# A change to a kernel

A Trainium2 kernel in raw Bass. Each change is traced through the code before it is run; then its result is given, and at the end why.

## The inputs

From the reference program:

~~~python
D_MODEL = 1024
BATCH = 1
SEQ = 1024
DEPTH = 1
D_SSM = D_MODEL
SSM_GROUP = 16
N_SSM_GROUPS = D_SSM // SSM_GROUP
SSM_STATE = 64
DT_MIN = 1e-3
DT_MAX = 1e-1
D_CONV = D_MODEL
CONV_WIDTH = 31
D_FF = ((8 * D_MODEL // 3 + 127) // 128) * 128
FFN_RESIDUAL_SCALE = 0.5
D_IN_PROJ = D_SSM + 2 * D_CONV + 2 * D_MODEL
RMS_EPS = 1e-6
LN_EPS = 1e-5
kernel_name = "macaron_s5_conformer_gated_hybrid"
~~~

The reference program's inputs, by name, type and shape:

~~~text
x: float32 [1, 1024, 1024]
norm_ffn1_g: float32 [1, 1024]
w_ffn1_up: float32 [1, 1024, 5632]
w_ffn1_down: float32 [1, 2816, 1024]
norm_mix_g: float32 [1, 1024]
w_in: float32 [1, 1024, 5120]
ssm_a_re: float32 [1, 64, 64]
ssm_a_im: float32 [1, 64, 64]
ssm_log_dt: float32 [1, 64]
ssm_b_re: float32 [1, 64, 64, 16]
ssm_b_im: float32 [1, 64, 64, 16]
ssm_c_re: float32 [1, 64, 16, 64]
ssm_c_im: float32 [1, 64, 16, 64]
ssm_d: float32 [1, 1024]
w_ssm_glu: float32 [1, 1024, 2048]
conv_dw_w: float32 [1, 31, 1, 1024]
conv_dw_b: float32 [1, 1024]
conv_ln_g: float32 [1, 1024]
conv_ln_b: float32 [1, 1024]
w_conv_pw: float32 [1, 1024, 1024]
w_out: float32 [1, 1024, 1024]
norm_ffn2_g: float32 [1, 1024]
w_ffn2_up: float32 [1, 1024, 5632]
w_ffn2_down: float32 [1, 2816, 1024]
norm_final_g: float32 [1024]
~~~

## The kernel

This version passes the check below. Parts that the changes do not touch are left out, as marked.

~~~python
from collections import namedtuple
from contextlib import ExitStack
import math
import numpy as np
import concourse.bass as bass
from concourse import mybir
from concourse.alu_op_type import AluOpType as ALU
F32 = mybir.dt.float32
F32R = mybir.dt.float32r
I32 = mybir.dt.int32
ACT = mybir.ActivationFunctionType
P = 128
D = 1024
L = 1024
KT = D // P
DFF = ((8 * D // 3 + 127) // 128) * 128
FT = DFF // P
FI = FT // 2
HW = 512
J = 8
C = L // J
SG = 16
NS = 64
NG = D // SG
GQ = P // SG
PR = GQ // 2
NP = NG // 2
# ... lines 28 to 31 left out
LN_EPS = 1e-5
GELU_A = 0.044715
# ... lines 34 to 44 stand in the diff
ORD = (1, 5, 2, 6, 3, 7, 4)
# ... lines 46 to 51 stand in the diff
    return g * 2 + (i + UBASE[S]), g + (i + UBASE[S]) // 2, i % 2
def number(p):
    return p if isinstance(p, int) else p[0] * 2 + p[1]
def after(p, n):
    return p + n if isinstance(p, int) else (p[0], p[1] + n)
def step_at(S, p, t):
    g, i = t if isinstance(t, tuple) else (0, t)
    z = S.z0 + p * S.steps + i
    return g * 4 + z, g + z // RING, z % RING
# ... lines 61 to 66 left out
T_ALL = T_M8 + PR
# ... lines 68 to 79 left out
        self.sem, self.n = sem, 0
# ... lines 81 to 84 left out
def build(nc, x, norm_ffn1_g, w_ffn1_up, w_ffn1_down, norm_mix_g, w_in, ssm_a_re, ssm_a_im, ssm_log_dt,
# ... lines 86 to 95 left out
    def sem(name):
        return ctx.enter_context(nc.semaphore(name))
    def sems(name, n):
        return [sem(f"{name}{i}") for i in range(n)]
    def scratch(name, shape):
        return nc.dram_tensor(name, shape, F32).ap()
# ... lines 102 to 107 stand in the diff
    d_y = scratch("d_y", [P, L])
    d_gelu = scratch("d_gelu", [KT, P, L])
    d_conv = scratch("d_conv", [KT, P, L])
    d_ga = scratch("d_ga", [KT, P, L])
    d_gb = scratch("d_gb", [KT, P, L])
    d_ma = scratch("d_ma", [KT, P, L])
    XT = sb("XT", [P, KT, L])
# ... lines 115 to 124 left out
    G = [sb(f"G{h}", [P, HW]) for h in range(2)]
    TAB = sb("TAB", [P, T_ALL])
    RT = sb("RT", [P, 2, PR, P])
    S = sb("S", [P, 2, PR, C + 1])
    TMP = sb("TMP", [P, 3, HW])
# ... lines 130 to 132 left out
    s167b = over("Alo", 3 * 4 * HW, "s167b", [P, HW])[:, :]
# ... lines 134 to 151 left out
    rt = RT[:, :, :, :].rearrange("p a b c -> p (a b c)")
    sf = S[:, :, :, :].rearrange("p a b c -> p (a b c)")
# ... lines 154 to 165 left out
    small4 = tf[:, Q0:Q0 + 2 * PR * 32].rearrange("p (a r c) -> p a r c", a=2, c=32)
    assert Q0 + 2 * PR * 32 <= 3 * HW
    tok = sb("tok", [P, 5, J])
    frfi = sb("frfi", [P, 2, NP])
# ... lines 170 to 177 left out
    NB = len(glb)
    GBB = [TAB[:, L:2 * L], TAB[:, 2 * L:3 * L]]
    MAB = [rt, tf[:, 0:L]]
    SQ4 = [nrm[:, i, :] for i in range(4)]
    LS = [rt[:, 0:HW], rt[:, HW:L]]
    af, alf = [b[:, :, :].rearrange("p s n -> p (s n)") for b in (Ahi, Alo)]
    df, dlf = [b[:, :, :].rearrange("p s n -> p (s n)") for b in (Dhi, Dlo)]
    at4 = lambda flat, i: flat[:, i * HW:(i + 1) * HW]
    def raw_d(S, i):
        if S is FFN1:
# ... lines 188 to 198 stand in the diff
    whi = {x: at4(a, i) for x, (a, b, i) in SLOT.items()}
    wlo = {x: at4(b, i) for x, (a, b, i) in SLOT.items()}
    RAW = [[Wraw[:, s, 4 * kh:4 * kh + 4, :].rearrange("p k n -> p (k n)") for s in range(2) for kh in range(2)],
           [XT[:, 4 + s, kh * HW:(kh + 1) * HW] for s in range(2) for kh in range(2)]]
# ... lines 203 to 212 left out
    junk = G[0][:, :]
    def xo(S, h, j):
        return XT[:, j if S is FFN1 else 4 * h + j, :]
    def xn(name, h, j):
        return XT[:, {"nf1": 4 * h + j, "nmx": 4 * h + j, "nf2": j}[name], :]
    GF = tf[:, 0:D]
    dwn = TAB[0:TAPS, 0:D]
# ... lines 220 to 226 stand in the diff
    R_PW = R_GLU + KT
    R_FFN2 = R_PW + KT // 2
    R_END = R_FFN2 + N2
    w_raw, w_hi, w_lo = sem("w_raw"), sem("w_hi"), sem("w_lo")
    d_raw, d_hi, d_lo = sem("d_raw"), sem("d_hi"), sem("d_lo")
    gu_full, gu_free = sems("gu_full", 2), sems("gu_free", 2)
    g_ready = sems("g_ready", 2)
    const = sem("const")
# ... lines 235 to 237 left out
    gain_ld, gain_tr = sem("gain_ld"), sem("gain_tr")
    rd_raw, ra_raw = sems("rd_raw", RING), sems("ra_raw", RING)
    rd_hi, rd_lo, ra_hi, ra_lo = sem("rd_hi"), sem("rd_lo"), sem("ra_hi"), sem("ra_lo")
    act_saved = sems("act_saved", 2)
    rw = [sems(f"rw{b}", 2) for b in range(2)]
    u_add, u_hi, u_lo, u_prod, u_c = sem("u_add"), sem("u_hi"), sem("u_lo"), sem("u_prod"), sem("u_c")
# ... lines 244 to 257 stand in the diff
    def norm_at(name, key, value):
        return norm[key], NORM_BASE[name][key] + value
    FIN_STEPS = 12
    RS_STEPS = {"nf1": 11, "nmx": 12, "nf2": 12}
    GAIN = {"nf1": 0, "nmx": 1, "nf2": 2}
    m = {k: sem("m_" + k) for k in (
# ... lines 264 to 268 left out
    b_ = {k: sem("b_" + k) for k in (
        "gl_hi gl_lo ga_ld t p_hi p_lo gb_ld m m2 m_hi m_lo fin_ld fin_sq fin_chain fin_g fin_out fin_out6").split()}
# ... lines 271 to 275 left out
    hs = [slice(0, HW), slice(HW, L)]
    f32 = lambda ap: ap.bitcast(F32)
    BANKS = [PD, PUf]
# ... lines 279 to 282 left out
    def wait(eng, sem_, value):
        if not isinstance(value, int) or value > 0:
            eng.wait_ge(sem_, value)
# ... lines 286 to 290 left out
    def proj_phase(eng, S, p, step, behind={}):
        def one(t):
            step(S, p, t)
            if t in behind:
                behind[t]()
        for t in range(RING):
            one(t)
        last = RING
        if S.steps > 2 * RING:
            last = 12 if p == 2 else 20
            with eng.Fori(1, last // RING) as g:
                for i in range(RING):
                    step(S, p, (g, i))
        for t in range(last, S.steps):
            one(t)
    @block.sync
    def _(sp):
        for j in range(4):
            sp.dma_start(XT[:, j, :], x_rows[j]).then_inc(x_ld[j], 16)
        def load_pair(src, col0, col1, raw_free):
# ... lines 311 to 313 left out
            sp.dma_start(Wraw[:, 1], src[:, :, bass.ds(col1, P)]).then_inc(w_raw, 16)
        def load_unit(dst, src, raw_free):
# ... lines 316 to 318 left out
            sp.dma_start(dst, src).then_inc(d_raw, 16)
        def rows_of(w, t, n):
            return w[t * n:(t + 1) * n] if isinstance(t, int) else w[bass.ds(t[0] * (RING * n) + t[1] * n, n)]
# ... lines 322 to 328 stand in the diff
            sp.dma_start(raw_d(S, slot), rows_of(w, t, P)[:, hs[dh]]).then_inc(rd_raw[slot], 16)
            if S.a0 is not None:
                if S is not FFN1 or p or t not in range(RING):
                    sp.wait_ge(ra_lo, n - (S.z0 - S.a0 + RING - 1))
# ... lines 333 to 338 stand in the diff
        def store_rows(S, h, dst):
            for j in range(4):
                sp.wait_ge(x_add, 4 * (S.p0 + 2 * h + 1) + j + 1)
                sp.dma_start(dst[4 * h + j], xo(S, h, j)).then_inc(x_st, 16)
        def load_blocks(S, up, p):
            q, turn, b = pair_at(S, p)
# ... lines 345 to 398 left out
        def mix_first():
            sp.wait_ge(u_lo, 7 * NSP)
            mix_pair(0, 0)
            sp.wait_ge(u_c, 7 * NSP)
            mix_unit(0)
# ... lines 404 to 410 stand in the diff
            sp.wait_ge(*norm_at("nmx", "tr", KT))
            load_rows(FFN1, 1, x_rows)
        for p in range(4):
            proj_phase(sp, FFN1, p, load_step if p else first_steps,
# ... lines 415 to 436 left out
        def mix_loads(q, first, last):
# ... lines 438 to 458 left out
            src = d_u.rearrange("(g i) (j c) -> j i g c", g=GQ, j=J)
# ... lines 460 to 557 left out
        def residuals():
            sp.wait_ge(b_["m_lo"], 2 * KT)
            for h in range(2):
                load_rows(OUTP, h, d_x)
        for p in range(4):
            proj_phase(sp, OUTP, p, lambda S, p, t: None if p == 0 and t < RING else load_step(S, p, t),
# ... lines 564 to 576 stand in the diff
                if j == 6:
                    sp.wait_ge(b_["fin_out6"], 1)
# ... lines 579 to 587 stand in the diff
        sp.wait_ge(m["y_saved"], 16 * J * KT)
    @block.gpsimd
    def _(pool):
        g = nc.gpsimd
        g.memset(ones[:, :], 1.0 / D).then_inc(const, 1)
# ... lines 593 to 597 left out
        def step(ins):
            nonlocal n
            ins.then_inc(tab_chain, 1)
            n += 1
            pool.wait_ge(tab_chain, n)
# ... lines 603 to 608 left out
        for dst, src in small:
# ... lines 610 to 626 left out
        def slot(i, e=8):
# ... lines 628 to 649 left out
        one = lambda ap: ap.unsqueeze(1)
# ... lines 651 to 694 left out
        def par_powers():
# ... lines 696 to 702 left out
            for w in (1, 2, 4):
# ... lines 704 to 706 left out
                t1, t2 = slot(0, w), slot(1, w)
# ... lines 708 to 713 left out
        def par_den():
            pool.wait_ge(par_in, 1)
            pool.wait_ge(dw_in, 1)
            ar1, ai1 = one(a_re), one(a_im)
# ... lines 718 to 724 stand in the diff
            t1, t2 = slot(1, 1), slot(2, 1)
            step(g.tensor_scalar(nr, PW[:, 0, 1:2], -1.0, None, ALU.add))
            pool.wait_ge(par_rec, 1)
            step(g.tensor_tensor(t1, nr, ar1, ALU.mult))
# ... lines 729 to 759 left out
        for e in range(5):
            w = 2 ** e
            c1, s1 = [EE[:, a, e, :].unsqueeze(2).to_broadcast([P, NP, w]) for a in range(2)]
            t1 = TAB[:, 0:NP * w].rearrange("p (r c) -> p r c", c=w)
# ... lines 764 to 769 left out
            step(g.tensor_tensor(t1, c0, s1, ALU.mult))
            step(g.tensor_tensor(s2, s2, t1, ALU.add))
        pool.dma_start(d_small, cs32).then_inc(small_saved, 16)
# ... lines 773 to 779 stand in the diff
                return [view[:, a].rearrange("p r (t i) -> p r t i", i=SG) for a in range(2)]
            def wide(src, nt):
                return [src[:, a, r4, :].unsqueeze(2).to_broadcast([P, PR, nt, SG]) for a in range(2)]
            ba, ca = table(BA), table(CA)
            bw, cw = wide(Bb, J), wide(CT, J + 1)
            wait(pool, ba_saved, q * 16)
            wait(pool, ca_saved, q * 16)
# ... lines 787 to 793 left out
            pool.dma_start(d_tab[q, :, 0:T_CAR], TAB[:, 0:T_CAR]).then_inc(ba_saved, 16)
            wait(pool, rot_saved, q * 16)
# ... lines 796 to 799 left out
            step(g.tensor_tensor(ca[1], pw_[1][0], cw[1], ALU.mult))
            step(g.tensor_tensor(sc9, pw_[1][1], cw[0], ALU.mult))
# ... lines 802 to 808 stand in the diff
            for e in (5, 6):
                w = 2 ** e
                c1, s1 = [EE[:, a, e, r4].unsqueeze(2).to_broadcast([P, PR, w]) for a in range(2)]
                t1 = Bsc[:, 0:PR * w].rearrange("p (r c) -> p r c", c=w)
# ... lines 813 to 818 left out
                step(g.tensor_tensor(t1, c0, s1, ALU.mult))
                step(g.tensor_tensor(s2, s2, t1, ALU.add))
            pool.dma_start(d_tab[q, :, T_COS:T_ALL], TAB[:, T_COS:T_ALL]).then_inc(rot_saved, 16)
# ... lines 822 to 843 stand in the diff
        pe.wait_ge(const, 3)
        def turn(name, h, kq):
            pe.wait_ge(*norm_at(name, "xn", 4 * (h + 1)))
            banks = turn_banks(name, h, kq)
            if name == "nf1":
                if (h, kq) != (0, 0):
                    pe.wait_ge(vec_in, 1)
                wait(pe, *norm_at(name, "lo", (8 + 4 * kq) * h))
# ... lines 852 to 881 left out
        def proj_step(S, p, t, js=range(4), done=True):
            n, turn_, slot = step_at(S, p, t)
            h = p // 2
            first, last = t in (0,) if isinstance(t, int) else False, isinstance(t, int) and t == S.steps - 1
            pe.wait_ge(rd_lo, n + 1)
            if S.a0 is not None:
                pe.wait_ge(ra_lo, n + (S.a0 - S.z0 + 1))
            for j in js:
                o_ = BANKS[p % 2][j][:, :]
                if S.a0 is None:
                    hi, lo = [b[:, t, h * HW + j * P:h * HW + (j + 1) * P] for b in (Hhi, Hlo)]
                else:
                    hi, lo = [at4(b, slot)[:, j * P:(j + 1) * P] for b in (af, alf)]
                if first:
                    bank_wait(S, p, j)
                mm(o_, hi, at4(df, slot), start=first, stop=False)
                mm(o_, hi, at4(dlf, slot), start=False, stop=False)
                mm_last = mm(o_, lo, at4(df, slot), start=False, stop=last)
                if last:
                    mm_last.then_inc(dn_full, 1)
            if done and not last:
# ... lines 903 to 912 stand in the diff
                    pe.wait_ge(gu_free[0], R_FFN2)
# ... lines 914 to 920 stand in the diff
                pe.wait_ge(gu_free[1], R_FFN2)
# ... lines 922 to 942 stand in the diff
        def pair_waits(r, h):
            if h == 0:
                pe.wait_ge(w_lo, r + 1)
            wait(pe, gu_free[h], r)
        def pair_tiles(r, s, h, ready, ks, behind={}):
# ... lines 948 to 966 left out
        def plain_half(r0, r, h, ready, behind={}):
# ... lines 968 to 1007 left out
        def fast_ffn(S, r0, name, between=lambda: None):
# ... lines 1009 to 1045 left out
        def kernel_of_chunk(q):
# ... lines 1047 to 1049 left out
            for g2 in range(2):
                at = slice(NS * g2, NS * g2 + NS)
# ... lines 1052 to 1056 left out
        def mix(q, first, end=False):
# ... lines 1058 to 1085 left out
            for g in range(GQ):
                at = slice(NS * (g % 2), NS * (g % 2) + NS)
# ... lines 1088 to 1097 left out
        def glu(i, behind=({},) * 4):
# ... lines 1099 to 1121 left out
            for h in range(2):
                pair_half(R_PW + n, n % 2, h, lambda k, h: (b_["p_lo"], KT * h + k + 1))
# ... lines 1124 to 1130 stand in the diff
        act.dma_start(rows[0:KT, 0:P], norm_ffn1_g[0].rearrange("(k p) -> k p", p=P)).then_inc(gain_ld, 16)
        def x_square(j):
            act.wait_ge(x_ld[j], 16)
            if j:
                act.wait_ge(*norm_at("nf1", "sq", j))
            fn(af[:, 0:D], XT[:, j, :], ACT.Square, accum_out=tok[:, 0, j:j + 1]).then_inc(norm["sq"], 1)
        def turned(name, h, kq):
            act.wait_ge(vec_in, 1 if name == "nf1" else 3)
            for k in range(4 * kq, 4 * kq + 4):
                act.wait_ge(*norm_at(name, "tr", KT * h + k + 1))
                gain = GAIN[name] * KT + k
                fn(Hhi[:, k, hs[h]], turn_banks(name, h, kq)[k % 4][:, :], ACT.Copy, scale=vecs[:, gain:gain + 1])\
                    .then_inc(norm["hi"], 1)
# ... lines 1144 to 1147 left out
        def scaled(name, S, h):
            act.wait_ge(*norm_at(name, "rs", RS_STEPS[name] * (h + 1)))
            if h == 0:
                act.wait_ge(x_st, 16 * {"nmx": 4, "nf2": J + 4}[name])
            elif name == "nmx":
                act.wait_ge(ra_lo, 4 * FT)
            else:
                act.wait_ge(*norm_at(name, "tr", KT))
            for j in range(4):
                fn(xn(name, h, j), xo(S, h, j), ACT.Copy, scale=tok[:, 1, 4 * h + j:4 * h + j + 1]).then_inc(norm["xn"], 1)
# ... lines 1158 to 1173 stand in the diff
            if isinstance(t, int) and t < RING:
                slot_free(S, p, t)
            else:
                g, i = t if isinstance(t, tuple) else (0, t)
                act.wait_ge(r_used, g * 4 + (S.used0 + p * (S.steps - 1) + i - RING + 1))
            fn(at4(df, slot), raw_d(S, slot), ACT.Copy).then_inc(rd_hi, 1)
            if S.a0 is not None:
                act.wait_ge(ra_raw[slot], turn_ * 16 + (16 - (S.z0 - S.a0) * 4))
                fn(at4(af, slot), raw_a(S, slot), ACT.Copy).then_inc(ra_hi, 1)
# ... lines 1183 to 1194 left out
        def params():
# ... lines 1196 to 1202 left out
            for n in range(4):
                v = PD[(n + 1) % 4][:, :].rearrange("p (r a i) -> p a r i", a=2, i=SG)
                for g2 in range(2):
                    at = slice(NS * g2, NS * g2 + NS)
# ... lines 1207 to 1215 left out
        def split_unit(u, s, used, value):
            act.wait_ge(d_raw, u * 16 + 16)
            wait(act, used, value)
            fn(Dhi[:, s, :], Draw[:, :], ACT.Copy).then_inc(d_hi, 1)
        def proj(S, name):
            for p in range(4):
                behind = {}
                if p:
# ... lines 1224 to 1235 stand in the diff
                else:
                    proj_phase(act, S, p, split_step, behind)
        def plain_silu(S, r0, saved0, r, h):
            act.wait_ge(gu_full[r], r0 + h + 1)
            wait(act, act_saved[h], r * 16 + saved0)
            fn(G[h][:, :], PU[r][0][:, :], ACT.Silu).then_inc(g_ready[h], 1)
        def hi_w(S, p, x):
            q, turn, b = pair_at(S, p)
            if x in (1, 2, 4):
                act.wait_ge(rw[b][x == 4], turn * 32 + 32)
            else:
                act.wait_ge(u_add, q * 4 + {5: S1, 7: S3, 6: S2, 3: S4}[x])
            if isinstance(p, int) and p == 0:
                act.wait_ge(*(norm_at("nf1", "sq", J) if S is FFN1 else (dn_full, 4 * S.p0)))
# ... lines 1250 to 1259 stand in the diff
                fn(hi_ps(x), f32(whi[x]), ACT.Copy).then_inc(u_hc, 1)
        def hi_t(S, r0, n):
            base = UBASE[S] // NSP
# ... lines 1263 to 1271 left out
        def hold_s1(S, r):
            q = pair_at(S, r)[0]
            act.wait_ge(u_prod, q * 7 + POS[1])
            if not isinstance(q, int) or q:
                act.wait_ge(u_c, q * 7 + (C_S167 - 7))
            fn(s1b, PUf[0][:, :], ACT.Copy).then_inc(u_s1, 1)
        def hold_s5(S, r):
            q = pair_at(S, r)[0]
# ... lines 1280 to 1289 stand in the diff
            act.wait_ge(act_saved[0], number(r) * 16 + (saved0 + 32))
            fn(g1b, PUf[0][:, :], ACT.Silu).then_inc(u_g1, 1)
        def silu_2(S, r):
            q = pair_at(S, r)[0]
            act.wait_ge(u_c, q * 7 + C_12)
            fn(s16b, s16b, ACT.Silu).then_inc(u_g2, 1)
# ... lines 1296 to 1368 left out
        def gelu_hi(n):
            if n < 2 * (KT - 1):
                k, h = n % (KT - 1), n // (KT - 1)
                act.wait_ge(gl_ld[n % NB], 16 * (n // NB + 2))
                src = glb[n % NB]
            else:
                k, h = KT - 1, n - 2 * (KT - 1)
                act.wait_ge(m["gelu"], 2 * (KT - 1) + h + 1)
                src = YC[:, hs[h]]
# ... lines 1378 to 1453 left out
        def glu(i, behind=lambda s, h: None):
# ... lines 1455 to 1512 left out
            split_pair(R_PW + n + 2, n % 2)
        proj(OUTP, "nf2")
# ... lines 1515 to 1522 stand in the diff
            fn(XT[:, j, :], XT[:, j, :], ACT.Copy, scale=tok[:, 1, j:j + 1]).then_inc(b_["fin_out"], 1)
    @block.vector
    def _(dve):
        v = nc.vector
        tt, ts, stt = v.tensor_tensor, v.tensor_scalar, v.scalar_tensor_tensor
# ... lines 1528 to 1533 left out
        def split_step(S, p, t):
            n, turn_, slot = step_at(S, p, t)
            dve.wait_ge(rd_hi, n + 1)
            tt(at4(dlf, slot), raw_d(S, slot), f32(at4(df, slot)), ALU.subtract).then_inc(rd_lo, 1)
            if S.a0 is not None:
                dve.wait_ge(ra_hi, n + (S.a0 - S.z0 + 1))
                tt(at4(alf, slot), raw_a(S, slot), f32(at4(af, slot)), ALU.subtract).then_inc(ra_lo, 1)
        def rsqrt(dst, src, eps, chain, room=(NV, NT), between={}):
            i = 0
            def step(ins):
                nonlocal i
                chain.up(ins)
                if i in between:
                    between[i]()
                i += 1
                dve.wait_ge(chain.sem, chain.n)
# ... lines 1550 to 1556 left out
        def turned(name, h, kq):
            dve.wait_ge(vec_in, 1 if name == "nf1" else 3)
            for k in range(4 * kq, 4 * kq + 4):
                dve.wait_ge(*norm_at(name, "hi", KT * h + k + 1))
                gain = GAIN[name] * KT + k
                stt(Hlo[:, k, hs[h]], turn_banks(name, h, kq)[k % 4][:, :], vecs[:, gain:gain + 1], f32(Hhi[:, k, hs[h]]),
                    ALU.mult, ALU.subtract).then_inc(norm["lo"], 1)
        def rows_rsqrt(chain, cols_, halves):
            def step(ins):
                dve.wait_ge(chain.sem, chain.up(ins))
            ss, r, nv, nt, s2 = [tok[:, i, cols_] for i in range(5)]
            if halves:
                step(tt(ss, ss, s2, ALU.add))
            step(ts(nv, ss, 1.0 / D, RMS_EPS, ALU.mult, ALU.add))
            step(ts(r.bitcast(I32), nv.bitcast(I32), -0.5, RSQRT_SEED, ALU.mult, ALU.add))
            for _ in range(3):
                step(stt(nt, r, -0.5, r, ALU.mult, ALU.mult))
                step(tt(nt, nt, nv, ALU.mult))
                step(stt(r, nt, 1.5, r, ALU.add, ALU.mult))
        norm_chain = Count(norm["rs"])
        fin_chain = Count(b_["fin_chain"])
        def row_scale(name, h):
            dve.wait_ge(*norm_at(name, "sq", 4 * (h + 1) if name == "nf1" else 8 * (h + 1)))
            rows_rsqrt(norm_chain, slice(4 * h, 4 * h + 4), name != "nf1")
        def added(S, p, j):
            h, dh = divmod(p, 2)
            dve.wait_ge(dn_full, 4 * (S.p0 + p) + j + 1)
            at, bank = xo(S, h, j)[:, hs[dh]], BANKS[p % 2][j][:, :]
            if S is OUTP:
                ins = tt(at, bank, at, ALU.add)
            else:
# ... lines 1588 to 1600 stand in the diff
                    behind[2] = lambda: added_all(S, p - 1)
# ... lines 1602 to 1618 stand in the diff
                stt(XT[:, j, :], XT[:, j, :], tok[:, 1, j:j + 1], GF, ALU.mult, ALU.mult).then_inc(b_["fin_out"], 1)
        def fin_half():
            dve.wait_ge(b_["fin_sq"], 12)
            for j in range(4, J):
# ... lines 1623 to 1629 stand in the diff
                    at = XT[:, 4 + j, HW:D]
                    tt(at, at, GF[:, HW:D], ALU.mult).then_inc(b_["fin_g"], 1)
# ... lines 1632 to 1638 stand in the diff
            dve.wait_ge(g_ready[h], g0 + r + 1)
# ... lines 1640 to 1647 stand in the diff
                tt(wlo[x], raw_of[b][x], f32(whi[x]), ALU.subtract).then_inc(u_lo, 1)
        def add_w(S, p, which):
            q, turn, b = pair_at(S, p)
            A11, A12, A21, A22 = RAW[b]
            if which == S1:
                dve.wait_ge(rw[b][1], turn * 32 + 32)
# ... lines 1654 to 1681 left out
        def comb_12(S, r):
            q = pair_at(S, r)[0]
            dve.wait_ge(u_prod, q * 7 + POS[3])
            dve.wait_ge(u_c, q * 7 + C_S16)
            tt(s16b, s16b, PUf[2][:, :], ALU.add).then_inc(u_c, 1)
        def comb_s167(S, r):
            q = pair_at(S, r)[0]
            dve.wait_ge(u_prod, q * 7 + POS[7])
            tt(s167b, s1b, PUf[1][:, :], ALU.add).then_inc(u_c, 1)
        def comb_22(S, r):
# ... lines 1692 to 1698 stand in the diff
        def comb_21(S, r):
            q = pair_at(S, r)[0]
            dve.wait_ge(u_prod, q * 7 + POS[4])
            tt(s167b, s167b, PUf[3][:, :], ALU.add).then_inc(u_c, 1)
            dve.wait_ge(u_g1, q + 1)
            dve.wait_ge(u_c, q * 7 + C_21)
            tt(g1b, g1b, s167b, ALU.mult).then_inc(u_c, 1)
        def fast_ffn(S, r0, g0, saved, name):
# ... lines 1707 to 1729 left out
            minus(3, 2, 3)
            dve.wait_ge(t_add, t0 + 6)
# ... lines 1732 to 1738 stand in the diff
            lo_w(S, 0, 3)
            dve.wait_ge(t_add, t0 + 7)
# ... lines 1741 to 1798 left out
        for kq in range(2):
            turned("nf1", 0, kq)
        split_pair(1, 1)
# ... lines 1802 to 1808 stand in the diff
            turned("nmx", 1, kq)
        tables_saved(dve)
        dve.wait_ge(x_st, 16 * J)
        dve.wait_ge(*norm_at("nmx", "tr", 2 * KT))
# ... lines 1813 to 1842 left out
        def gelu_lo(n):
            if n < 2 * (KT - 1):
                k, h, src = n % (KT - 1), n // (KT - 1), glb[n % NB]
            else:
                k, h = KT - 1, n - 2 * (KT - 1)
                src = YC[:, hs[h]]
            dve.wait_ge(b_["gl_hi"], n + 1)
            tt(Hlo[:, k, hs[h]], src, f32(Hhi[:, k, hs[h]]), ALU.subtract).then_inc(b_["gl_lo"], 1)
        def mix(q, first, last=False):
# ... lines 1852 to 1876 left out
            def step(ins):
                nonlocal n
                ins.then_inc(m["chain"], 1)
                n += 1
                dve.wait_ge(m["chain"], q * ROT + n)
# ... lines 1882 to 1886 left out
            t0, t1, t2 = TMP[:, 0, :], TMP[:, 1, :], TMP[:, 2, :]
# ... lines 1888 to 1899 left out
            b3 = lambda ap: ap.rearrange("p (r c) -> p r c", c=C)
# ... lines 1901 to 1929 left out
        def glu(i, behind=lambda c: None):
# ... lines 1931 to 1989 left out
        for n in range(KT // 2):
# ... lines 1991 to 1994 left out
            for h in range(2):
# ... lines 1996 to 2003 left out
                    tt(xt, xt, MAB[a][:, hs[h]], ALU.add).then_inc(b_["m"], 1)
# ... lines 2005 to 2019 stand in the diff
        "ssm_b_re", "ssm_b_im", "ssm_c_re", "ssm_c_im", "ssm_d", "w_ssm_glu", "conv_dw_w", "conv_dw_b", "conv_ln_g",
        "conv_ln_b", "w_conv_pw", "w_out", "norm_ffn2_g", "w_ffn2_up", "w_ffn2_down", "norm_final_g"]
# ... lines 2022 to 2036 left out
~~~

## The check

Each version is built for the chip and then run in the instruction-level simulator with its race detector on. The run must end, and the outputs must be finite and agree with the reference within bounds. A version can fail by a data race, a semaphore race, a deadlock, NaN or inf, wrong values, a read of memory that it has not written, or a refusal by the build. The simulator fills memory that was never written with NaN and refuses most reads of bytes that still belong to an earlier tile. The race detector takes semaphore waits and drains, with what follows from them, as order. Queue order serves between TensorE's matmuls and transposes, except in the row-tile case below; on another engine it does not order a compute instruction's write after an earlier compute instruction's read, whatever the distance. It also counts as data races, when nothing orders them, two engines on one PSUM bank and 32-partition quadrant, reads included; two matmuls from different row tiles of one tiling mode into one bank and quadrant; and two Pool instructions in which different Q7 cores both read or both write the same 16 partitions, the cores being counted from each operand's start partition. A wait on an engine's compute instruction covers its earlier compute instructions. Most reads of SBUF or PSUM bytes last written under another tensor's name are refused, padding included.

## Change 1, to the kernel above

~~~diff
--- before.py
+++ after.py
@@ -34,11 +34,12 @@
 GELU_S = 2.0 * math.sqrt(2.0 / math.pi)
 RINT = 12582912.0
 RSQRT_SEED = 1597463007.0
+DEN_STEPS = 3
 RING = 4
 Proj = namedtuple("Proj", "steps z0 a0 p0 used0")
 FFN1 = Proj(FT, 0, 0, 0, 0)
 OUTP = Proj(KT, 4 * FT, None, 4, 4 * (FT - 1))
-FFN2 = Proj(FT, 4 * FT + 4 * KT, 4 * FT, 8, 4 * (FT - 1) + 4 * (KT - 1))
+FFN2 = Proj(FI, 4 * FT + 4 * KT, 4 * FT, 8, 4 * (FT - 1) + 4 * (KT - 1))
 N1, N2 = 2, 2
 NSP = FT - 2
 UBASE = {FFN1: 0, FFN2: NSP}
@@ -46,6 +47,12 @@
 POS = {x: n + 1 for n, x in enumerate(ORD)}
 S1, S3, S2, S4 = 1, 2, 3, 4
 HELD_BEFORE = {n: n - 3 if n > 3 else (n - 1) % 3 - 3 if n > 1 else 0 for n in range(1, 8)}
+D_ORD = (7, 5, 3, 4, 1, 2, 6)
+D_TO = {1: ((0, 0, 1), (1, 1, 1)), 2: ((1, 0, 1), (1, 1, -1)), 3: ((0, 1, 1), (1, 1, 1)), 4: ((0, 0, 1), (1, 0, 1)),
+        5: ((0, 0, -1), (0, 1, 1)), 6: ((1, 1, 1),), 7: ((0, 0, 1),)}
+D_ADDS = [4 * FFN2.p0 + 4 * sum(len(D_TO[x]) for x in D_ORD[:p]) for p in range(8)]
+A_S6, A_S2, A_S7, A_S1, A_S5 = range(5)
+B_T6, B_T4, B_T3, B_T1, B_T7 = range(5)
 C_S16, C_12, C_S167, C_22, C_ACT2, C_21, C_ACT1 = range(1, 8)
 def pair_at(S, p):
     g, i = p if isinstance(p, tuple) else (0, p)
@@ -102,6 +109,8 @@
     d_x = scratch("d_x", [J, P, D])
     d_x2 = scratch("d_x2", [J, P, D])
     d_act = scratch("d_act", [FT, P, L])
+    d_sa = scratch("d_sa", [FI, 5, P, HW])
+    d_sb = scratch("d_sb", [FI, 5, P, HW])
     d_tab = scratch("d_tab", [KT, P, T_ALL])
     d_small = scratch("d_small", [P, 2, NP, 32])
     d_u = scratch("d_u", [P, L])
@@ -188,11 +197,11 @@
             return XT[:, 4 + i // 2, (i % 2) * HW:(i % 2 + 1) * HW]
         if S is OUTP:
             return at4(Draw, i) if i < 2 else at4(TAB, i - 2)
-        return at4(rt, i) if i < 2 else at4(TAB, i - 2)
+        return RAW[0][i]
     def raw_a(S, i):
         if S is FFN1:
             return XT[:, 6 + i // 2, (i % 2) * HW:(i % 2 + 1) * HW]
-        return at4(TAB, 2 + i)
+        return at4(rt, i) if i < 2 else at4(sf, i - 2)
     s5b, sumb = at4(Draw, 0), at4(Draw, 1)
     g1b, s16b = G[0][:, :], G[1][:, :]
     SLOT = {1: (df, dlf, 0), 5: (af, alf, 0), 2: (df, dlf, 1), 6: (af, alf, 1), 3: (df, dlf, 2), 7: (af, alf, 2), 4: (df, dlf, 3)}
@@ -220,7 +229,7 @@
     PU = [[ctx.enter_context(nc.psum_tensor(f"PU{h}{s}", [P, HW], F32)) for s in range(2)] for h in range(2)]
     PD = [ctx.enter_context(nc.psum_tensor(f"PD{b}", [P, HW], F32)) for b in range(4)]
     hi_ps = lambda x: PD[(POS[x] - 1) % 3][:, :]
-    s5_of = lambda S: PD[3][:, :] if S is FFN1 else s5b
+    s5_ps = PD[3][:, :]
     PUf = [PU[0][0], PU[0][1], PU[1][0], PU[1][1]]
     R_MIX = N1
     R_GLU = R_MIX + 2 * KT
@@ -244,14 +253,15 @@
     u_hc = sem("u_hc")
     u_s1, u_s5, u_g1, u_g2 = sem("u_s1"), sem("u_s5"), sem("u_g1"), sem("u_g2")
     t_add, t_hi, t_lo = sem("t_add"), sem("t_hi"), sem("t_lo")
+    sa_st, sb_st = sem("sa_st"), sem("sb_st")
     r_used, dn_full = sem("r_used"), sem("dn_full")
     xr_ld, x_add, x_st = sem("xr_ld"), sem("x_add"), sem("x_st")
     row_ld, row_bc, row_tr, par_in, vec_in = sem("row_ld"), sem("row_bc"), sem("row_tr"), sem("par_in"), sem("vec_in")
     c_ld, c_tr, c_in, b_ld = sem("c_ld"), sem("c_tr"), sem("c_in"), sem("b_ld")
     dw_ld, dw_tr, dw_in = sem("dw_ld"), sem("dw_tr"), sem("dw_in")
-    tab_chain, den_in, par_rec = sem("tab_chain"), sem("den_in"), sem("par_rec")
+    tab_chain, par_rec = sem("tab_chain"), sem("par_rec")
     ba_saved, ca_saved, rot_saved = sem("ba_saved"), sem("ca_saved"), sem("rot_saved")
-    small_saved, small_ld = sem("small_saved"), sem("small_ld")
+    small_saved, pool_ld = sem("small_saved"), sem("pool_ld")
     norm = {k: sem("norm_" + k) for k in ("sq", "rs", "xn", "tr", "hi", "lo")}
     NORM_BASE = {"nf1": dict(sq=0, rs=0, xn=0, tr=0, hi=0, lo=0), "nmx": dict(sq=8, rs=22, xn=8, tr=16, hi=16, lo=16),
                  "nf2": dict(sq=24, rs=46, xn=16, tr=32, hi=32, lo=32)}
@@ -322,7 +332,7 @@
         def load_step(S, p, t):
             n, turn, slot = step_at(S, p, t)
             h, dh = divmod(p, 2)
-            w = {FFN1: w_ffn1_down, OUTP: w_out, FFN2: w_ffn2_down}[S][0]
+            w = {FFN1: w_ffn1_down, OUTP: w_out}[S][0]
             if S is not FFN1 or p or t not in range(RING):
                 sp.wait_ge(rd_lo, n - (RING - 1))
                 alone(sp)
@@ -333,6 +343,20 @@
                     alone(sp)
                 sp.dma_start(raw_a(S, slot), rows_of(d_act, t, 1).rearrange("a p n -> (a p) n")[:, hs[h]])\
                     .then_inc(ra_raw[slot], 16)
+        def load_product(p, t):
+            n, turn, slot = step_at(FFN2, p, t)
+            x = D_ORD[p]
+            down = w_ffn2_down[0]
+            weights = {2: down[2 * t * P:(2 * t + 1) * P, 0:HW], 5: down[(2 * t + 1) * P:(2 * t + 2) * P, HW:D],
+                       1: d_sb[t, B_T1], 3: d_sb[t, B_T3], 4: d_sb[t, B_T4], 6: d_sb[t, B_T6], 7: d_sb[t, B_T7]}[x]
+            acts = {3: d_act[2 * t][:, 0:HW], 4: d_act[2 * t + 1][:, HW:L],
+                    1: d_sa[t, A_S1], 2: d_sa[t, A_S2], 5: d_sa[t, A_S5], 6: d_sa[t, A_S6], 7: d_sa[t, A_S7]}[x]
+            sp.wait_ge(rd_lo, n - (RING - 1))
+            sp.dma_start(raw_d(FFN2, slot), weights).then_inc(rd_raw[slot], 16)
+            if p == 0:
+                sp.wait_ge(sa_st, 48 * (t + 1))
+            sp.wait_ge(ra_lo, n - (FFN2.z0 - FFN2.a0 + RING - 1))
+            sp.dma_start(raw_a(FFN2, slot), acts).then_inc(ra_raw[slot], 16)
         def load_rows(S, h, src):
             j0 = 0 if S is FFN1 else 4 * h
             sp.dma_start(XT[:, j0:j0 + 4, :], src[4 * h:4 * h + 4].rearrange("j c d -> c j d")).then_inc(xr_ld, 16)
@@ -404,7 +428,7 @@
         def first_steps(S, p, t):
             if t == 20:
                 for h in range(2):
-                    sp.wait_ge(act_saved[h], 16 * FT * (1 if S is FFN1 else 2))
+                    sp.wait_ge(act_saved[h], 16 * FT)
             if t not in range(RING):
                 load_step(S, p, t)
         def next_rows():
@@ -564,13 +588,15 @@
                        {0: {6: residuals}, 2: {3: lambda: store_rows(OUTP, 0, d_x2)}}.get(p, {}))
         store_rows(OUTP, 1, d_x2)
         fast_loads(FFN2, w_ffn2_up, R_FFN2)
-        sp.wait_ge(act_saved[0], 16 * (FT + RING))
+        sp.wait_ge(u_lo, 7 * (UBASE[FFN2] + NSP - 1))
+        sp.wait_ge(sb_st, 48 * FI)
         for t in range(RING):
-            load_step(FFN2, 0, t)
+            load_product(0, t)
         for h in (1, 0):
             store_half(FFN2, NSP - 1, h)
         def rows_after_mix(h):
             sp.wait_ge(x_st, 16 * 2 * J)
+            sp.wait_ge(u_prod, 7 * 2 * NSP)
             load_rows(FFN2, h, d_x2)
         def store_out(h):
             for j in range(4 * h, 4 * h + 4):
@@ -579,9 +605,14 @@
                 else:
                     sp.wait_ge(b_["fin_out"], min(j, 6) + 1)
                 sp.dma_start(out_rows[j], XT[:, j, :]).then_inc(out_saved, 16)
-        for p in range(4):
-            proj_phase(sp, FFN2, p, load_step if p else first_steps,
-                       [{20: lambda: rows_after_mix(0)}, {20: lambda: rows_after_mix(1)}, {20: lambda: store_out(0)}, {}][p])
+        for p in range(7):
+            for t in range(FI):
+                if p or t >= RING:
+                    load_product(p, t)
+                if (p, t) in ((0, 6), (1, 6)):
+                    rows_after_mix(p)
+                if (p, t) == (6, 4):
+                    store_out(0)
         store_out(1)
         sp.wait_ge(out_saved, 16 * J)
         sp.wait_ge(m["u_saved"], 16 * KT)
@@ -718,7 +749,7 @@
             t1, t2 = slot(1, 1), slot(2, 1)
             step(g.tensor_tensor(t1, ar1, ar1, ALU.mult))
             step(g.tensor_tensor(t2, ai1, ai1, ALU.mult))
-            g.tensor_tensor(one(frfi[:, 0, :]), t1, t2, ALU.add).then_inc(den_in, 1)
+            step(g.tensor_tensor(one(frfi[:, 0, :]), t1, t2, ALU.add))
         def par_factor():
             ar1, ai1 = one(a_re), one(a_im)
             nr, ni, den = slot(0, 1), PW[:, 1, 1:2], one(frfi[:, 1, :])
@@ -773,7 +804,7 @@
         pool.wait_ge(small_saved, 16)
         def tile_table(q):
             r4 = slice(q * PR, (q + 1) * PR)
-            pool.dma_start(small4, d_small[:, :, r4, :]).then_inc(small_ld, 16)
+            pool.dma_start(small4, d_small[:, :, r4, :]).then_inc(pool_ld, 16)
             pw_ = [[PW[:, a, 0:nt, r4].rearrange("p t r -> p r t").unsqueeze(3).to_broadcast([P, PR, nt, SG])
                     for a in range(2)] for nt in (J, J + 1)]
             def table(view):
@@ -802,7 +833,7 @@
             step(g.tensor_tensor(ca[1], ca[1], sc9, ALU.subtract))
             pool.dma_start(d_tab[q, :, T_CAR:T_COS], TAB[:, T_CAR:T_COS]).then_inc(ca_saved, 16)
             step(g.tensor_copy(M8q, M8[:, r4]))
-            pool.wait_ge(small_ld, q * 16 + 16)
+            pool.wait_ge(pool_ld, q * 16 + 16)
             cs = TAB[:, T_COS:T_M8].rearrange("p (a r c) -> p a r c", a=2, c=C)
             step(g.tensor_copy(cs[:, :, :, 0:32], small4))
             co, si = cs[:, 0], cs[:, 1]
@@ -822,22 +853,60 @@
         for q in range(KT):
             tile_table(q)
         tables_saved(pool)
-        n = 0
+        added = 0
         for ks, sem_, value in (((5, 6), l["ld_early"], 16 * 3), ((0, 1, 2, 3, 7), l["ld"], 16 * (KT - 3))):
             pool.wait_ge(sem_, value)
             for h in range(2):
                 for k in ks:
-                    wait(pool, l["macc"], n)
+                    wait(pool, l["macc"], added)
                     g.tensor_tensor(LS[h], XT[:, 4, hs[h]] if k == 5 else LS[h], XT[:, k, hs[h]], ALU.add)\
                         .then_inc(l["macc"], 1)
-                    n += 1
-        for n in range(2 * KT):
-            if n % KT:
-                pool.wait_ge(l["sq"], n + 1)
-                wait(pool, l["vacc"], n - 1 - n // KT)
-                g.tensor_tensor(LS[n // KT], LS[n // KT], SQ4[n % 4], ALU.add).then_inc(l["vacc"], 1)
+                    added += 1
+        for i in range(2 * KT):
+            if i % KT:
+                pool.wait_ge(l["sq"], i + 1)
+                wait(pool, l["vacc"], i - 1 - i // KT)
+                g.tensor_tensor(LS[i // KT], LS[i // KT], SQ4[i % 4], ALU.add).then_inc(l["vacc"], 1)
         pool.wait_ge(b_["m"], 2 * KT)
         pool.dma_start(GF, norm_final_g.partition_broadcast(P)).then_inc(b_["fin_ld"], 16)
+        blocks = TAB[:, 0:4 * HW].rearrange("p (a n) -> p a n", a=2)
+        b0, b1, b2, b3, extra1, extra2 = [at4(TAB, i) for i in range(6)]
+        extras = TAB[:, 4 * HW:6 * HW].rearrange("p (a n) -> p a n", a=2)
+        halves = lambda a: TAB[:, a * HW:(a + 2) * HW].rearrange("p (a n) -> p a n", a=2)
+        rows_p = lambda ap: ap.rearrange("a p n -> p a n")
+        def take(src, stores, loads):
+            wait(pool, sb_st, 48 * stores[0])
+            wait(pool, sa_st, 48 * stores[1])
+            pool.dma_start(blocks, src).then_inc(pool_ld, 16)
+            pool.wait_ge(pool_ld, 16 * (KT + loads))
+        def weight_sums(c):
+            take(w_ffn2_down[0][2 * c * P:(2 * c + 2) * P].rearrange("(a p) n -> p a n", p=P), (c, max(c - 1, 0)), max(2 * c, c + 1))
+            step(g.tensor_tensor(extra1, b0, b3, ALU.add))
+            step(g.tensor_tensor(extra2, b2, b3, ALU.add))
+            pool.dma_start(rows_p(d_sb[c, B_T1:B_T7 + 1]), extras).then_inc(sb_st, 16)
+            step(g.tensor_tensor(b2, b2, b0, ALU.subtract))
+            step(g.tensor_tensor(b3, b1, b3, ALU.subtract))
+            pool.dma_start(rows_p(d_sb[c, B_T4:B_T3 + 1]), halves(2)).then_inc(sb_st, 16)
+            step(g.tensor_tensor(b1, b0, b1, ALU.add))
+            pool.dma_start(d_sb[c, B_T6], b1).then_inc(sb_st, 16)
+        def act_sums(c):
+            for h in range(2):
+                pool.wait_ge(act_saved[h], 16 * (FT + 2 * c + 2))
+            take(rows_p(d_act[2 * c:2 * c + 2]), (min(c + 2, FI), c), min(2 * c + 3, FI + c + 1))
+            step(g.tensor_tensor(extra1, b0, b3, ALU.add))
+            step(g.tensor_tensor(extra2, b0, b2, ALU.add))
+            pool.dma_start(rows_p(d_sa[c, A_S1:A_S5 + 1]), extras).then_inc(sa_st, 16)
+            step(g.tensor_tensor(b0, b1, b0, ALU.subtract))
+            step(g.tensor_tensor(b1, b1, b3, ALU.add))
+            pool.dma_start(rows_p(d_sa[c, A_S6:A_S2 + 1]), halves(0)).then_inc(sa_st, 16)
+            step(g.tensor_tensor(b2, b2, b3, ALU.subtract))
+            pool.dma_start(d_sa[c, A_S7], b2).then_inc(sa_st, 16)
+        pool.wait_ge(rd_lo, FFN2.z0)
+        weight_sums(0)
+        for c in range(FI):
+            if c + 1 < FI:
+                weight_sums(c + 1)
+            act_sums(c)
     @block.tensor
     def _(pe):
         mm, tr = nc.tensor.matmul, nc.tensor.transpose
@@ -903,10 +972,10 @@
                 mm_last.then_inc(r_used, 1)
         def bank_wait(S, p, j):
             if j == 0:
-                if S is FFN1 and p == 0:
+                if S in UBASE and p == 0:
                     pe.wait_ge(c_in, 8)
-                    pe.wait_ge(u_lo, 7 * NSP)
-                    pe.wait_ge(u_c, 7 * (NSP - 1) + C_22)
+                    pe.wait_ge(u_lo, 7 * (UBASE[S] + NSP))
+                    pe.wait_ge(u_c, 7 * (UBASE[S] + NSP - 1) + C_22)
                 if p == 1 and S in UBASE:
                     pe.wait_ge(u_c, 7 * (UBASE[S] + NSP))
                 elif p == 1:
@@ -914,7 +983,7 @@
                 if p == 3 and S is not FFN2:
                     pe.wait_ge(*norm_at("nmx" if S is FFN1 else "nf2", "lo", KT))
                 if p >= 2:
-                    pe.wait_ge(x_add, 4 * (S.p0 + p - 1))
+                    pe.wait_ge(x_add, D_ADDS[p - 1] if S is FFN2 else 4 * (S.p0 + p - 1))
                 if p == 2 and S is OUTP:
                     pe.wait_ge(b_["m_lo"], 2 * KT)
             if j == 2 and p == 1 and S not in UBASE:
@@ -922,21 +991,16 @@
         def proj(S, name):
             for p in range(4):
                 behind = {}
-                if p == 2 and name:
+                if p == 2:
                     behind = {t: lambda kq=kq: turn(name, 0, kq) for kq, t in enumerate((12, 14) if S is FFN1 else (3, 5))}
-                if p == 3 and not name:
-                    for t in range(RING):
-                        proj_step(S, p, t)
-                    with pe.Fori(1, 4) as g:
-                        for i in range(RING):
-                            proj_step(S, p, (g, i))
-                    for t in (16, 17):
-                        proj_step(S, p, t)
-                    for j in range(4):
-                        for t in range(18, FT):
-                            proj_step(S, p, t, [j], j == 3)
-                else:
-                    proj_phase(pe, S, p, proj_step, behind)
+                proj_phase(pe, S, p, proj_step, behind)
+        def down():
+            for p in range(7):
+                for t in range(FI if p < 6 else FI - RING):
+                    proj_step(FFN2, p, t)
+            for j in range(4):
+                for t in range(FI - RING, FI):
+                    proj_step(FFN2, 6, t, [j], j == 3)
         def pair_half(r, s, h, ready, behind={}):
             pair_waits(r, h)
             pair_tiles(r, s, h, ready, range(KT), behind)
@@ -1124,7 +1188,7 @@
         pe.wait_ge(b_["m_lo"], KT)
         proj(OUTP, "nf2")
         fast_ffn(FFN2, R_FFN2, "nf2")
-        proj(FFN2, None)
+        down()
     @block.scalar
     def _(act):
         fn = nc.scalar.activation
@@ -1158,16 +1222,33 @@
         def squares(name, S, p):
             h, dh = divmod(p, 2)
             if S.a0 is not None:
-                act.wait_ge(act_saved[0], 16 * (FT if S is FFN1 else 2 * FT))
+                act.wait_ge(act_saved[0], 16 * FT)
             else:
                 act.wait_ge(ma_saved[0], 16 * KT)
             for j in range(4):
                 act.wait_ge(x_add, 4 * (S.p0 + p) + j + 1)
                 if p or j:
-                    act.wait_ge(*(norm_at(name, "sq", 4 * p + j) if name else (b_["fin_sq"], 4 * p + j)))
+                    act.wait_ge(*norm_at(name, "sq", 4 * p + j))
                 n = 4 * h + j
-                fn(junk, xo(S, h, j)[:, hs[dh]], ACT.Square, accum_out=tok[:, 4 * dh, n:n + 1])\
-                    .then_inc(norm["sq"] if name else b_["fin_sq"], 1)
+                fn(junk, xo(S, h, j)[:, hs[dh]], ACT.Square, accum_out=tok[:, 4 * dh, n:n + 1]).then_inc(norm["sq"], 1)
+        def fin_squares(h, dh, p, done):
+            act.wait_ge(act_saved[0], 16 * 2 * FT)
+            for j in range(4):
+                act.wait_ge(x_add, D_ADDS[p] + len(D_TO[D_ORD[p]]) * (j + 1))
+                wait(act, b_["fin_sq"], done + j)
+                n = 4 * h + j
+                fn(junk, xo(FFN2, h, j)[:, hs[dh]], ACT.Square, accum_out=tok[:, 4 * dh, n:n + 1]).then_inc(b_["fin_sq"], 1)
+        def down():
+            for p in range(7):
+                for t in range(FI):
+                    if p or t >= RING:
+                        split_step(FFN2, p, t)
+                    if (p, t) == (3, 7):
+                        fin_squares(0, 1, 2, 0)
+                    if (p, t) == (5, 7):
+                        fin_squares(0, 0, 4, 4)
+                    if (p, t) == (6, 7):
+                        fin_squares(1, 0, 5, 8)
         def split_step(S, p, t):
             n, turn_, slot = step_at(S, p, t)
             act.wait_ge(rd_raw[slot], turn_ * 16 + 16)
@@ -1224,12 +1305,12 @@
                     behind[3] = lambda: squares(name, S, p - 1)
                 if p in (1, 2) and S is FFN1:
                     behind[20] = lambda: split_pair(R_MIX + p - 1, p - 1)
-                if p == 2 and name:
+                if p == 2:
                     early, mid, late = (12, 15, 18) if S is FFN1 else (4, 5, 7)
                     behind[early] = lambda: scaled(name, S, 0)
                     behind[mid] = lambda: turned(name, 0, 0)
                     behind[late] = lambda: turned(name, 0, 1)
-                if p == 0 and S is not OUTP:
+                if p == 0 and S is FFN1:
                     proj_phase(act, S, p, lambda S, p, t: None if t in range(RING) else split_step(S, p, t), behind)
                 elif p == 0:
                     proj_phase(act, S, p, lambda S, p, t: None if t in range(RING) else split_step(S, p, t), {RING - 1: lambda: m_hi(1)})
@@ -1250,10 +1331,10 @@
             else:
                 act.wait_ge(u_prod, q * 7 + (POS[x] - 7))
             fn(whi[x], raw_of[b][x], ACT.Copy).then_inc(u_hi, 1)
-            if S is FFN1 and not (isinstance(p, int) and p == 0):
+            if not (isinstance(p, int) and p == 0):
                 if isinstance(p, int) and p == 1 and POS[x] <= 3:
                     act.wait_ge(c_in, 8)
-                    act.wait_ge(*norm_at("nf1", "lo", 2 * KT))
+                    act.wait_ge(*norm_at("nf1" if S is FFN1 else "nf2", "lo", 2 * KT))
                 else:
                     act.wait_ge(u_lo, q * 7 + HELD_BEFORE[POS[x]])
                 act.wait_ge(u_hi, q * 7 + POS[x])
@@ -1280,10 +1361,10 @@
             act.wait_ge(u_prod, q * 7 + POS[5])
             if not isinstance(q, int) or q:
                 act.wait_ge(u_c, q * 7 + (C_ACT2 - 7))
-            if S is FFN1 and isinstance(r, int) and r == 0:
+            if isinstance(r, int) and r == 0:
                 act.wait_ge(c_in, 8)
-                act.wait_ge(*norm_at("nf1", "lo", 2 * KT))
-            fn(s5_of(S), PUf[2][:, :], ACT.Copy).then_inc(u_s5, 1)
+                act.wait_ge(*norm_at("nf1" if S is FFN1 else "nf2", "lo", 2 * KT))
+            fn(s5_ps, PUf[2][:, :], ACT.Copy).then_inc(u_s5, 1)
         def silu_1(S, r, saved0):
             q = pair_at(S, r)[0]
             act.wait_ge(u_prod, q * 7 + POS[2])
@@ -1515,8 +1596,8 @@
         squares("nf2", OUTP, 3)
         scaled("nf2", OUTP, 1)
         fast_ffn(FFN2, R_FFN2, 16 * FT, "nf2")
-        proj(FFN2, None)
-        squares(None, FFN2, 3)
+        down()
+        fin_squares(1, 1, 6, 12)
         for j in (4, 5, 7):
             act.wait_ge(b_["fin_g"], 4 + (j - 3))
             act.wait_ge(b_["fin_chain"], FIN_STEPS * (2 if j < 6 else 3))
@@ -1588,13 +1669,13 @@
                 ins = stt(at, bank, 0.5, at, ALU.mult, ALU.add)
             ins.then_inc(x_add, 1)
         def rows_in(S, h):
-            dve.wait_ge(xr_ld, {FFN1: 16 * (h + 1), OUTP: 64, FFN2: 80 + 16 * h}[S])
+            dve.wait_ge(xr_ld, {FFN1: 16 * (h + 1), OUTP: 64}[S])
         def added_all(S, p):
             if p % 2 == 0:
                 rows_in(S, p // 2)
             for j in range(4):
                 added(S, p, j)
-        def proj(S, name, chained):
+        def proj(S, name):
             for p in range(4):
                 behind = {}
                 if p:
@@ -1602,17 +1683,34 @@
                 if p in (1, 2) and S is FFN1:
                     behind[20] = lambda: split_pair(R_MIX + p - 1, p - 1)
                 if p == 2:
-                    behind[3] = chained
-                    if name:
-                        mid, late = (15, 18) if S is FFN1 else (5, 7)
-                        behind[mid] = lambda: turned(name, 0, 0)
-                        behind[late] = lambda: turned(name, 0, 1)
-                    else:
-                        behind[12] = fin_early
-                if p == 3 and not name:
-                    behind[20] = fin_half
+                    behind[3] = lambda: row_scale(name, 0)
+                    mid, late = (15, 18) if S is FFN1 else (5, 7)
+                    behind[mid] = lambda: turned(name, 0, 0)
+                    behind[late] = lambda: turned(name, 0, 1)
                 proj_phase(dve, S, p, (lambda S, p, t: None if t in range(RING) else split_step(S, p, t)) if p == 0
                            else split_step, behind)
+        def gather(p, j):
+            dve.wait_ge(dn_full, 4 * (FFN2.p0 + p) + j + 1)
+            dve.wait_ge(x_add, D_ADDS[p])
+            for h, dh, sign in D_TO[D_ORD[p]]:
+                at = xo(FFN2, h, j)[:, hs[dh]]
+                stt(at, BANKS[p % 2][j][:, :], 0.5 * sign, at, ALU.mult, ALU.add).then_inc(x_add, 1)
+        def down():
+            for p in range(7):
+                for t in range(FI):
+                    if p or t >= RING:
+                        split_step(FFN2, p, t)
+                    if p and 2 <= t < 6:
+                        if t == 2 and p in (1, 3):
+                            dve.wait_ge(xr_ld, {1: 80, 3: 96}[p])
+                        gather(p - 1, t - 2)
+                    if (p, t) == (5, 8):
+                        dve.wait_ge(b_["fin_sq"], 8)
+                        rows_rsqrt(fin_chain, slice(0, 4), True)
+                    if (p, t) == (5, 10):
+                        fin_early()
+                    if (p, t) == (6, 8):
+                        fin_half()
         def fin_early():
             dve.wait_ge(b_["fin_ld"], 16)
             for j in range(4):
@@ -1623,7 +1721,7 @@
                 tt(XT[:, j, 0:HW], XT[:, j, 0:HW], GF[:, 0:HW], ALU.mult).then_inc(b_["fin_g"], 1)
         def fin_late():
             for j in (0, 1):
-                added(FFN2, 3, j)
+                gather(6, j)
             for c in (0, 2):
                 for j in (c, c + 1):
                     dve.wait_ge(b_["fin_sq"], 12 + j + 1)
@@ -1632,7 +1730,7 @@
                 rows_rsqrt(fin_chain, slice(4 + c, 6 + c), True)
                 if c == 0:
                     for j in (2, 3):
-                        added(FFN2, 3, j)
+                        gather(6, j)
             dve.wait_ge(b_["fin_g"], 8)
             ts(XT[:, 6, :], XT[:, 6, :], tok[:, 1, 6:7], None, ALU.mult).then_inc(b_["fin_out6"], 1)
         def plain_act(r0, g0, r, h):
@@ -1640,8 +1738,8 @@
             tt(G[h][:, :], G[h][:, :], PU[r][1][:, :], ALU.mult).then_inc(gu_free[r], 1)
         def lo_w(S, p, x):
             q, turn, b = pair_at(S, p)
-            if S is FFN1 and not (isinstance(p, int) and p == 0):
-                dve.wait_ge(u_hc, q * 7 + (POS[x] - 7))
+            if not (isinstance(p, int) and p == 0):
+                dve.wait_ge(u_hc, q * 7 + (POS[x] - (7 if S is FFN1 else 14)))
                 tt(wlo[x], raw_of[b][x], hi_ps(x), ALU.subtract).then_inc(u_lo, 1)
             else:
                 dve.wait_ge(u_hi, q * 7 + POS[x])
@@ -1692,7 +1790,7 @@
             q = pair_at(S, r)[0]
             dve.wait_ge(u_s5, q + 1)
             dve.wait_ge(u_c, q * 7 + C_S167)
-            tt(s5b, s167b, s5_of(S), ALU.add).then_inc(u_c, 1)
+            tt(s5b, s167b, s5_ps, ALU.add).then_inc(u_c, 1)
             dve.wait_ge(u_g2, q + 1)
             dve.wait_ge(u_c, q * 7 + C_22)
             tt(s16b, s16b, s5b, ALU.mult).then_inc(u_c, 1)
@@ -1732,7 +1830,7 @@
             minus(2, 2, 1)
             plain_act(r0, g0, 1, 1)
             if S is FFN1:
-                dve.wait_ge(den_in, 1)
+                dve.wait_ge(tab_chain, DEN_STEPS)
                 v.reciprocal(frfi[:, 1, :], frfi[:, 0, :]).then_inc(par_rec, 1)
             lo_t(S, 2)
             lo_w(S, 0, 6)
@@ -1802,7 +1900,7 @@
         row_scale("nf1", 1)
         x_scale(1)
         fast_ffn(FFN1, 0, 0, 0, "nf1")
-        proj(FFN1, "nmx", lambda: row_scale("nmx", 0))
+        proj(FFN1, "nmx")
         added_all(FFN1, 3)
         row_scale("nmx", 1)
         for kq in range(2):
@@ -2005,15 +2103,11 @@
                 if n == KT // 2 - 1:
                     lo_half(h, b_["m_hi"], b_["m_lo"])
             split_pair(R_PW + n + 2, n % 2)
-        proj(OUTP, "nf2", lambda: row_scale("nf2", 0))
+        proj(OUTP, "nf2")
         added_all(OUTP, 3)
         row_scale("nf2", 1)
         fast_ffn(FFN2, R_FFN2, N1 + 2 * KT, 16 * FT, "nf2")
-        def fin_chain_early():
-            dve.wait_ge(b_["fin_sq"], 8)
-            rows_rsqrt(fin_chain, slice(0, 4), True)
-        proj(FFN2, None, fin_chain_early)
-        dve.wait_ge(xr_ld, 96)
+        down()
         fin_late()
     ctx.close()
 _INS = ["x", "norm_ffn1_g", "w_ffn1_up", "w_ffn1_down", "norm_mix_g", "w_in", "ssm_a_re", "ssm_a_im", "ssm_log_dt",
~~~

### Trace

1. Hunks in order.
 - Constants: `DEN_STEPS`, FFN2 `steps` 22 to 11, `D_ORD`, `D_TO`, `D_ADDS`, A_*/B_* indices. DRAM `d_sa`, `d_sb`.
 - `raw_d` of FFN2 becomes `RAW[0]` (Wraw); `raw_a` becomes `rt`/`sf`. `s5_ps` is PD[3] for both FFNs.
 - Semaphores: `sa_st`, `sb_st` added, `den_in` removed, `small_ld` renamed `pool_ld`.
 - sync: `load_product`, new waits before the first FFN2 loads, `rows_after_mix` moved to t=6 of products 0 and 1, `store_out(0)` at (6,4).
 - Pool: den through `step`, loop variables renamed, `weight_sums`, `act_sums`.
 - PE: `bank_wait` for FFN2, `down`. ACT: `fin_squares`, `down`, held hi copies for FFN2. DVE: `gather`, `down`, `lo_w` offset 14.

2. Algebra. `blocks` puts chunk 2c in b0,b1 and chunk 2c+1 in b2,b3. For acts b0=A11, b1=A21, b2=A12, b3=A22; for weights b0=B11, b1=B12, b2=B21, b3=B22. The weight sums are T1=B11+B22, T7=B21+B22, T4=B21-B11, T3=B12-B22, T6=B11+B12. They go to slices 3:5, 1:3 and 0, matching B_T6..B_T7. The act sums S1, S5, S6=A21-A11, S2=A21+A22, S7=A12-A22 match their indices too. `D_TO` gives C11=M1+M4-M5+M7, C12=M3+M5, C21=M2+M4, C22=M1-M2+M3+M6. The values are right.

3. Counts. FT=22, FI=11, z0=120, a0=88, used0=112. `D_ADDS` = 32,36,44,52,60,68,76,80. PE product p≥2 waits `D_ADDS[p-1]`, which is the end of gather p-2, the last reader of its bank set. `r_used` is 10 per product; the ACT wait 112+10p+t-3 covers step t-4. The first `ra_raw` wait is 30*16+16-128 = 368, the 23rd load of slot 0, after FFN1's 22. These agree.

4. Pool chain. Does `take` name the right load? ws(0)=1, ws(1)=2, act(0)=3, ws(2)=4, act(9)=21, act(10)=min(23,22)=22, on top of KT table loads. The store waits (c, c-1) and (c+2, c) cover all previous stores before TAB is refilled. Inside a chunk no compute writes a block that a store in flight reads: after `halves(2)` is stored only b1 is written; after `halves(0)` only b2. `step` uses `nonlocal n`, and the renamed loops no longer overwrite n.

5. TAB ownership. OUTP's raw slots 2 and 3 are in TAB; `pool.wait_ge(rd_lo, FFN2.z0)` puts the sums after all 120 splits. TAB reaches 3L for `GBB`, so 6*HW columns fit.

6. Act chunk reads. `act_saved` is waited on at 16*(22+2c+2). Could a later store fill the count? `silu_1` waits for all earlier stores of G[0] before rewriting it, so the stores on that semaphore are serial. G[1]'s corresponding lines are left out.

7. Deadlock. sync waits `sb_st` 48*11 before storing the last chunk. `weight_sums(10)` runs at c=9, after `act_sums(8)`, needing chunks up to 17; the last, unstored one is 21. `load_product(0,3)` needs `sa_st` 192, so chunks up to 7. No cycle here.

8. Wraw reuse. The last pair, 19, is b=1, in XT rows 4 and 5; pair 18 is in Wraw. `u_lo >= 7*(UBASE[FFN2] + NSP - 1)` covers pair 18's low parts, each behind its hi copy. `rt` was last an operand of the mixing phase, before `m_lo`; other uses of `sf` are left out.

9. PSUM. FFN2's first held pair has q=21, and `u_hc` then stands at 7*19 from FFN1, so 7q+POS-14 is exact. PD is protected from product 0 by `u_lo` at 7*40 and `u_c` to C_22, covering hi_ps and s5_ps.

10. den. DVE now waits `tab_chain >= 3`. It is right if par_den's three steps come first; the call order is left out, so nothing is concluded.

11. Residual rows. `xr_ld` is one semaphore for both row loads; its base after FFN1 and OUTP is 64. sync issues load h=0 after `load_product(0, 6)` and load h=1 after `load_product(1, 6)`. DVE waits `{1: 80, 3: 96}[p]`. Can load h=1 be in flight while DVE stands at 80?

12. By hand: `load_product(1, 6)` has n = 120+11+6 = 137, so it waits `rd_lo >= 134` and `ra_lo >= 137-35 = 102`. DVE's step (1,2) is n = 133; its `split_step` raises rd_lo to 134 and ra_lo to 102. Only after that split does `if t == 2 and p in (1, 3): dve.wait_ge(xr_ld, 80)` stand. Both sync waits can therefore be met before DVE has passed its wait.

13. Does another line hold load h=1 back? `rows_after_mix(1)` waits x_st 16*2*J and `u_prod` 7*2*NSP; both already passed for h=0. No sync line waits on `xr_ld`, and `load_product` does not look at it. Thus nothing orders the second load after the first has landed or after the wait of 80.

14. Effect. The Trainium skill's DMA page states that DMAs on one queue are not ordered in completion, and that with two DMAs in flight on one semaphore a wait for the first's count can be filled by the second's engines. Here 80 can be met partly by h=1, while `gather(0, j)` reads XT rows 0 to 3. Previously load h=1 was at t=20, which waited for split t=16, far behind DVE's wait at t=2; moving it to t=6 lost that order. OUTP, which issues both loads together, waits for the total 64 instead.

15. Final norm. C12 ends at product index 2, C11 at 4, C21 at 5, C22 at 6, and `fin_squares` uses p=2,4,5,6 with counts 0,4,8,12. DVE's waits on fin_sq 8 at (5,8) and 12 at (6,8) follow ACT work at (5,7) and (6,7) that needs only earlier gathers. `store_out(0)` at (6,4) needs fin_out from (5,10). No hang arises.

16. Weighing: algebra, counters and buffer reuse close on the printed lines. The remaining fault is the intermediate `xr_ld` wait of 80, which two unordered DMA loads can meet. In timing the first load probably lands long before, so values would likely be right, but a detector going by order should report a semaphore race. That is the forecast, with some doubt over the left-out lines.

Verdict before the run: it fails with a semaphore race (chance of passing: 24 in 100).

### Result

The version passed the check. It also gave the right result on a Trainium2 chip.

## Why change 1 passed

A near version deadlocked:

~~~text
DeadlockException: Deadlock detected!
simulate(): machine quiescent with 7 timeline(s) still parked — deadlock:
  Core 0: DVE waits for ACT, ACT waits for DVE.
  The program has branches, so an instruction said to be still to come may never run.
  Core 0: DVE is stuck at I-14015 (TensorTensor, kernel.py:1618): rd_hi (Sem132) is 157 and must be >= 158. ACT I-11262 (Activation, kernel.py:1260) would add 1, but comes 5 instructions after I-11255, where ACT is stuck; 39 more instructions would add to it.
[cut]
~~~

From that version to this one:

~~~diff
--- before.py
+++ after.py
@@ -1244,9 +1244,9 @@
                     if p or t >= RING:
                         split_step(FFN2, p, t)
-                    if (p, t) == (3, 3):
+                    if (p, t) == (3, 7):
                         fin_squares(0, 1, 2, 0)
-                    if (p, t) == (5, 3):
+                    if (p, t) == (5, 7):
                         fin_squares(0, 0, 4, 4)
-                    if (p, t) == (6, 3):
+                    if (p, t) == (6, 7):
                         fin_squares(1, 0, 5, 8)
         def split_step(S, p, t):
@@ -1705,10 +1705,10 @@
                             dve.wait_ge(xr_ld, {1: 80, 3: 96}[p])
                         gather(p - 1, t - 2)
-                    if (p, t) == (5, 7):
+                    if (p, t) == (5, 8):
                         dve.wait_ge(b_["fin_sq"], 8)
                         rows_rsqrt(fin_chain, slice(0, 4), True)
-                    if (p, t) == (5, 9):
+                    if (p, t) == (5, 10):
                         fin_early()
-                    if (p, t) == (6, 7):
+                    if (p, t) == (6, 8):
                         fin_half()
         def fin_early():
~~~

The easiest place to break is the handshake between ACT and DVE. `fin_squares(0, 1, 2, 0)` waits for `x_add` at `D_ADDS[p] + len(D_TO[D_ORD[p]]) * (j + 1)`, that is 46, 48, 50, 52. DVE raises these in `gather(p - 1, t - 2)` at (3,2) to (3,5), each after its own `split_step`, which needs ACT's high half of the same step.

The near version squared at (3,3). DVE was stuck on `rd_hi` 158, which is n = 157 = 120 + 33 + 4, step (3,4). The gathers of j = 0 and 1 were done; likely ACT stood at j = 2, waiting for 50. That gather comes after split (3,4), whose high half ACT issues only after the squares: a cycle. The line `if (p, t) == (3, 7):` puts the ACT splits of steps 4 to 7 first, so DVE can finish every gather. The same holds at (5,7) and (6,7).

The deciding rule comes from the code: each engine runs its program in order, so a wait must not need work that follows it. The message confirms it.

DVE's wait for `fin_sq` 8 at (5,8) needs nothing on ACT later than the squares at (5,7). By the code, 8 at the old (5,7) would not close this cycle either (not run alone).

The trace in hindsight. Step 13 went wrong: "Thus nothing orders the second load after the first has landed". Step 12's count is right, but `rd_lo >= 134` says more than it took. It needs split n = 133, hence ACT's full `rd_raw` wait on a weight load issued after `load_rows(FFN2, 0, d_x2)` on the same queue. Weights and rows span 128 partitions, so k = 16.

The Trainium skill's DMA page says that a semaphore increment lands only after every earlier write from that SDMA engine. All 16 such increments therefore put the first row load, its own increments included, before the second is issued, and `xr_ld` 80 cannot be mixed. Step 14's "80 can be met partly by h=1" and step 16's "remaining fault" are false with it: step 14 used only that page's warning. A k = 1 load issued between the two row loads would not give this order. That the detector credits this order is likely; the pass does not name the pair.

Step 15 never counted the squares at (3,7), which deadlocked at (3,3) in the near version, and closed the point in general words. Step 7's claim about chunk 21 rests on unprinted stores.

To carry over. When a wait is moved among interleaved engine loops, list the other engine's step that meets it and what that step needs from the waiting engine. Before calling two loads on one semaphore unordered, check whether a full 16-engine wait on a DMA issued between them already orders them.
